# A change to a kernel

A Trainium2 kernel in raw Bass. Each change is traced through the code before it is run; then its result is given, and at the end why.

## The inputs

From the reference program:

~~~python
D_MODEL = 2048
BATCH = 1
SEQ = 256
DEPTH = 1
CHUNK = 64
N_META = 16
Q_BLOCK = 128
N_BRANCH = 2
BRANCH_WIDTH = D_MODEL // 2
HD_A = 128
H_A = BRANCH_WIDTH // HD_A
KV_A = H_A // 2
ROT_A = HD_A // 4
H_IDX = D_MODEL // 128
D_IDX = 64
ROT_IDX = D_IDX // 4
TOPK_MAX = 256
DK_B = 128
H_B = BRANCH_WIDTH // DK_B
DV_B = BRANCH_WIDTH // H_B
ROPE_THETA = 500000.0
EPS = 1e-6
SPLIT_SIZES = (H_A * HD_A, KV_A * HD_A, KV_A * HD_A, BRANCH_WIDTH,
               H_IDX * D_IDX, D_IDX, H_IDX,
               H_B * DK_B, H_B * DK_B, H_B * DV_B, BRANCH_WIDTH,
               N_BRANCH * D_MODEL)
N_IN = sum(SPLIT_SIZES)
GRID_W = 64
CTX_LEN = 256
D_MIX = D_MODEL
HEAD_DIM = 128
NA_WIDTH = D_MIX // 2
NA_HEADS = NA_WIDTH // HEAD_DIM
NA_KH = 8
NA_KW = 16
FN_WIDTH = D_MIX // 4
FN_GROUPS = 4
FN_GROUP_DIM = FN_WIDTH // FN_GROUPS
HY_WIDTH = D_MIX - NA_WIDTH - FN_WIDTH
HY_ORDER = 2
HY_BANDS = 16
HY_EMB = 1 + 2 * HY_BANDS
HY_FILTER_HIDDEN = 64
HY_FAST_DECAY = 0.3
def setup_inputs(seed=0):
    out = dict(first_inputs(seed))
    for name, value in second_inputs(seed + 1).items():
        if name != "x":
            out[name + "_2"] = value
    return out
def setup_inputs(seed=0):
    import zlib
    import numpy as np
    out = dict(_drawn_inputs(seed))
    spreads = {}
    factors = {'hgrn_lb_logits': 8.0,
     'norm_g': 4.465,
     'q_norm_g': 8.0,
     'k_norm_g': 8.0,
     'idx_k_norm_g': 8.0,
     'hgrn_out_norm_g': 21.387,
     'norm1_g_2': 39.354,
     'norm2_g_2': 38.294,
     'na_rpb_2': 200.0,
     'hy_conv_b_2': 200.0,
     'hy_b1_2': 8.0,
     'hy_b2_2': 8.0,
     'hy_freq_2': 8.0,
     'hy_bias_2': 37.088,
     'mix_norm_g_2': 200.0,
     'ffn_conv_b_2': 54.655,
     'final_norm_g_2': 20.584}
    for name, (base, spread) in spreads.items():
        noise = np.random.default_rng([zlib.crc32(name.encode()), seed]).standard_normal(out[name].shape)
        drawn = base * np.exp(spread * noise) if base else spread * noise
        out[name] = jnp.asarray(drawn.astype(out[name].dtype))
    for name, factor in factors.items():
        out[name] = (out[name] * factor).astype(out[name].dtype)
    return out
~~~

## The kernel

This version passes the check below. Parts that the changes do not touch are left out, as marked.

~~~python
import concourse.bass as bass
from concourse import mybir
from contextlib import ExitStack
import numpy as np
D = 2048
KT = D // 128
SEQ = 256
META = 16
T = META + SEQ
TOPK = 64
EPS = 1e-6
NEG = -1e30
GONE = -3e38
UC = 256
CW = 1024
RW = 2 * CW
RING = 4
MEM = 544
C_QA, C_KA, C_VA, C_ZA, C_QI, C_KI = 0, 1024, 1536, 2048, 3072, 4096
C_WI, C_QB, C_FB, C_IB, C_ZB, C_G = 4160, 4176, 5200, 6224, 7248, 8272
V_ADAB, V_NG, V_N1 = 0, 96, 112
V_N2, V_C, V_CC, V_HCW, V_HCB, V_MIX = 128, 144, 160, 176, 212, 224
V_QN, V_KN, V_ON, V_LB, V_FCB, V_FCW2 = 240, 241, 242, 243, 259, 303
V_FCW0, V_FCW1, V_IK, V_END = 347, 391, 435, 436
PHASES = [("FB", "Tall", 4), ("QB", "Tx", 4), ("IB", "Tall", 4), ("QI", "Tx", 4), ("K", "K", 1), ("KA", "Tall", 2),
          ("QA", "Tx", 4), ("VA", "Tall", 2), ("ZB", "Tx", 4), ("ZA", "Tx", 4), ("GA", "Tx", 8), ("GB", "Tx", 8),
          ("E", "BR", 8), ("F", "T", 8),
          ("G", "T", 4), ("H", "N2", 4), ("IH", "T", 6), ("IF", "T", 2), ("J", "N2", 4), ("IQ", "T", 8),
          ("OA", "T8", 8), ("OB", "T8", 8),
          ("L", "T", 44), ("M0", "DN", 11), ("M1", "DN", 11)]
U0, NU, UNITS, C0, CHUNK = {}, {}, [], [], []
for _n, _k, _c in PHASES:
    U0[_n] = len(UNITS)
    NU[_n] = _c
    for _i in range(_c):
        C0.append(len(CHUNK))
        CHUNK += [(len(UNITS), _q) for _q in range(2 if _k == "T8" else 4)]
        UNITS.append((_n, _k, _i))
CHUNKS = len(CHUNK)
C0.append(CHUNKS)
START = {_n: C0[U0[_n]] for _n in U0}
FF = 5632
SECTIONS = 6
SH1, SC1, G1, SH2, SC2, G2 = range(SECTIONS)
ADA_PE, ADA_AT, ADA_SLOT, ADA_HALF, ADA_SUM = 32, {}, {}, {}, {}
def ada_tile_at(u, off, sum_at=None):
    n = len(ADA_SLOT)
    pair = CHUNK[C0[u]:C0[u + 1]][-1][1] == 1
    ADA_AT[u + pair, 0 if pair else 1] = n
    ADA_SLOT[n] = C0[u] + off
    if n >= ADA_PE:
        ADA_HALF[C0[u] + off] = n, 0
        ADA_HALF[C0[u] + off + 1] = n, 1
        ADA_SUM[n] = (sum_at, sum_at + 1024) if isinstance(sum_at, int) else sum_at
for _u in range(1, 33):
    ada_tile_at(_u, -1)
for _n in ("GB", "E"):
    for _u in range(0, 8, 2):
        ada_tile_at(U0[_n] + _u, -2, 2048)
for _u in range(8):
    ada_tile_at(U0["F"] + _u, -2, 20480)
for _u in range(8):
    ada_tile_at(U0["G"] + _u, -2, 24320)
for _u in range(7):
    ada_tile_at(U0["IH"] + _u, -2 if _u else 0, 10240)
ada_tile_at(U0["J"], -2, 4096)
for _u in (2, 3):
    ada_tile_at(U0["J"] + _u, -2, 6144)
for _u, _off in enumerate((2, 1, 0)):
    ada_tile_at(U0["IQ"] + _u, _off, 8192)
for _u, _off in enumerate((2, 1, 0, -2, -2)):
    ada_tile_at(U0["IQ"] + 3 + _u, _off, (21504, 20480))
for _u in range(0, 12, 2):
    ada_tile_at(U0["OA"] + _u, -2, (21504, 20480))
for _u in range(1, 32, 2):
    ada_tile_at(U0["L"] + _u, -2, 22528)
HOP_F, HOP_IH, HOP_J, FIRST_J, HOP_IQ, HOP_Y = 40, 56, 63, 64, 66, 69
CLOSE = [(0, 15, SH1, ADA_SLOT[15]), (16, 31, SC1, ADA_SLOT[31]), (32, 47, G1, START["F"] + 30), (48, 63, SH2, START["J"] + 8),
         (64, 79, SC2, START["OB"] + 6), (80, 95, G2, ADA_SLOT[95] + 4)]
CLOSE_AT = {_c[3]: _k for _k, _c in enumerate(CLOSE)}
PE_TILE = {ADA_SLOT[_n]: _n for _n in range(ADA_PE)}
FIRST_TILE = {_c[0]: _k for _k, _c in enumerate(CLOSE)}
def ada_done(n):
    return 2 * (n - ADA_PE) + 2
ENTRY, RELEASE, LOADED = {}, [], []
for _u, (_n, _k, _i) in enumerate(UNITS):
    for _h in range((C0[_u + 1] - C0[_u]) // 2):
        ENTRY["w", _u, _h] = len(RELEASE)
        RELEASE.append(("split_lo", C0[_u] + 2 * _h + 2))
        LOADED.append((3 if _k == "K" else 1) + (LOADED[-RING] if len(LOADED) >= RING else 0))
        if (_u, _h) in ADA_AT:
            ENTRY["ada", ADA_AT[_u, _h]] = len(RELEASE)
            _n = ADA_AT[_u, _h]
            RELEASE.append(("ada_mm", _n + 1) if _n < ADA_PE else ("ada_acc", ada_done(_n)))
            LOADED.append(1 + (LOADED[-RING] if len(LOADED) >= RING else 0))
TURN_AT = {(U0["IB"] + 1 + _n // 2, 2 * (_n % 2)): _n for _n in range(8)}
TURN_AT.update({(U0["VA"] + 1 + _n // 2, 2 * (_n % 2)): 8 + _n for _n in range(4)})
CONV_AT = {(U0["IH"] + 1 + _n // 2, 2 * (_n % 2)): _n for _n in range(12)}
PL_AT, _k = {}, 0
for _s in range(4, 15):
    _m = 2 if _s % 2 == 0 and _s < 14 else 1
    PL_AT[_s] = list(range(_k, _k + _m))
    _k += _m
S_SIG, S_F, S_LN, S_ONE, S_SCAN, S_DIST, S_QB, S_LV = 16, 17, 19, 20, 21, 29, 32, 34
S_BEXP, S_KD, S_KDT, S_OUT = 64, 68, 74, 84
S_NK, S_IX, S_TOP, S_IX1, S_TOP1, S_AT, S_Y = 92, 121, 129, 133, 141, 146, 167
S_CQ, S_CX, S_X1, S_SIN = START["E"] + 10, START["F"] + 3, START["G"] + 6, START["G"] + 2
S_G2 = CLOSE[5][3] + 3
S_FIL = START["IH"] + 1
S_Z = START["IF"] + 3
S_HN = START["J"] + 12
S_FD = START["J"] + 12
S_FLIP = START["IQ"] + 9
S_FH = START["IQ"] + 14
NA_AT = {a: START["IQ"] + 16 + a + (4 if a >= 12 else 0) for a in range(16)}
NA_OF = {s: a for a, s in NA_AT.items()}
S_NN = START["OA"] + 7
def evacuated(u, p):
    return (u - p) // 2 + 1 if u >= p else 0
def program(nc, A, out):
    F32, F32R, I32 = mybir.dt.float32, mybir.dt.float32r, mybir.dt.int32
    ACT = mybir.ActivationFunctionType
    ALU = mybir.AluOpType
    AX = mybir.AxisListType.X
    ctx = ExitStack()
    with ctx:
        top = [MEM]
        def at(name, shape, offset, dt=F32):
            return nc.alloc_sbuf_tensor_at(name, shape, dt, offset=4 * offset)
        def sb(name, shape, dt=F32):
            t = at(name, shape, top[0], dt)
            top[0] += -(-int(np.prod(shape[1:])) // 8) * 8
            return t
        sems = {}
        def S(name):
            if name not in sems:
                sems[name] = ctx.enter_context(nc.semaphore(name))
            return sems[name]
        raw = [sb(f"raw{i}", [128, RW]) for i in range(RING)]
        whi = [sb(f"whi{i}", [128, CW], F32R) for i in range(4)]
        wlo = [sb(f"wlo{i}", [128, CW], F32R) for i in range(4)]
        phi = sb("phi", [128, KT, T], F32R)
        plo = sb("plo", [128, KT, T], F32R)
        base = top[0]
        arena = sb("arena", [128, 29496])
        r_hi = at("r_hi", [128, KT, T], base + 18576, F32R)
        r_lo = at("r_lo", [128, KT, T], base + 22928, F32R)
        y_hi = at("y_hi", [128, KT, 256], base + 12288, F32R)
        y_lo = at("y_lo", [128, KT, 256], base + 23696, F32R)
        c_hi = at("c_hi", [128, KT, 256], base + 4096, F32R)
        c_lo = at("c_lo", [128, KT, 256], base + 8192, F32R)
        o_hi = at("o_hi", [128, 8, 256], base + 25856, F32R)
        o_lo = [at("o_lo0", [128, 4, 256], base + 27904, F32R), at("o_lo1", [128, 4, 256], base + 17408, F32R)]
        dhi = at("dhi", [128, 8, 256], base + 24576, F32R)
        dlo = at("dlo", [128, 8, 256], base + 26624, F32R)
        ident = sb("ident", [128, 128])
        mean1 = sb("mean1", [128, 128])
        cols = sb("cols", [128, V_END])
        ptmp = sb("ptmp", [128, 2, T])
        stat = sb("stat", [128, 64])
        small = sb("small", [128, 128])
        modL = sb("modL", [128, 96])
        modC = sb("modC", [128, 32])
        gains = sb("gains", [128, 48])
        cst = sb("cst", [128, 16, 32])
        ones32 = sb("ones32", [128, 32])
        ps = [ctx.enter_context(nc.psum_tensor(f"ps{i}", [128, 512], F32)) for i in range(8)]
        def R(a, *shape):
            n = int(np.prod(shape))
            v = arena[:, a:a + n]
            return v.rearrange("p (a b) -> p a b", a=shape[0]) if len(shape) == 2 else v
        def RA(a, *shape):
            return R(21300 + a, *shape)
        def rx(v, n):
            return v.rearrange("p (a b) -> p a b", a=n)
# ... lines 176 to 201 left out
        KD = R(10368, 8, 144)
        KDT = R(14592, 2, 256)
# ... lines 204 to 209 left out
        L, P, PT = R(13920, 2, T), R(14464, 3, T), R(15280, 2, 384)
# ... lines 211 to 228 left out
        AB = R(8192, 4, 512)
# ... lines 230 to 243 left out
        U = R(22784, 48, 64)
# ... lines 245 to 255 left out
        w_o = A["w_out"].rearrange("l (kt p) n -> p (l kt) n", p=128)
        w_ada = A["ada_w_2"].rearrange("l (kt p) n -> p (l kt) n", p=128)
        w_in2 = A["w_in_2"].rearrange("l (kt p) n -> p (l kt) n", p=128)
        w_o2 = A["w_out_2"].rearrange("l (kt p) n -> p (l kt) n", p=128)
        w_up = A["ffn_w_up_2"].rearrange("l (kt p) n -> p (l kt) n", p=128)
        w_dn = A["ffn_w_down_2"].rearrange("l (kt p) n -> p (l kt) n", p=128)
        def chunk_of(c):
            u, q = CHUNK[c]
            w = 576 if UNITS[u][1] == "K" else CW
            e = ENTRY["w", u, q // 2]
            return u, q, w, e, raw[e % RING][:, w * (q % 2):w * (q % 2) + w]
        def slots(first, last=None):
            last = last or first
            return range(START[first], C0[U0[last] + NU[last]])
        def wait_evacs(eng, u):
            for p in range(2):
                eng.wait_ge(S(f"gemm_free{p}"), evacuated(u, p))
        NQ = [(k_a[:, T * i:T * i + T], T, 1) for i in range(4)] + [(kiT, T, 3)] + \
             [(q_a[:, 512 * i:512 * i + 512], 512, 2) for i in range(4)] + [(q_i[:, 512 * i:512 * i + 512], 512, 0) for i in range(4)]
        NNORM = 9
        def rope_of(c):
            chunk, w, kind = NQ[c]
            tab = rope_i if kind in (0, 3) else rope_a
            if w == T:
                cs = [tab[:, i, :] for i in range(2)]
                sh = chunk
            else:
                cs = [tab[:, i, META:T].unsqueeze(1).to_broadcast([128, 2, 256]) for i in range(2)]
                sh = rx(chunk, 2)
            gain = {1: cols[:, V_KN:V_KN + 1], 2: cols[:, V_QN:V_QN + 1], 3: cols[:, V_IK:V_IK + 1], 0: None}[kind]
            return chunk, w, sh, cs, gain, perm[:, 1 if kind in (0, 3) else 0, :]
        block = ctx.enter_context(nc.Block())
        @block.sync
        def _(sp):
            sp.dma_start(cols[:, :], A["vecT"]).then_inc(S("vec_in"), 16)
            def load_x(g):
                sp.dma_start(xT[:, 4 * g:4 * g + 4, :], A["xT"][:, 4 * g:4 * g + 4, :]).then_inc(S(f"x_in{g}"), 16)
            load_x(0)
            load_x(1)
            def slot_free(e):
                if e >= RING:
                    name, n = RELEASE[e - RING]
                    sp.wait_ge(S(name), n)
            def load(src, u, c, k0=0):
                for h in range((C0[u + 1] - C0[u]) // 2):
                    e = ENTRY["w", u, h]
                    slot_free(e)
                    dst = rx(raw[e % RING][:, :], 8)
                    if e == 0:
                        for k in (0, 4):
                            sp.dma_start(dst[:, k:k + 4, :], src[:, k:k + 4, c:c + UC]).then_inc(S("loaded0" if k else "first_in"), 16)
                            load_x(3 if k else 2)
                    else:
                        sp.dma_start(dst, src[:, k0 + 8 * h:k0 + 8 * h + 8, c:c + UC]).then_inc(S(f"loaded{e % RING}"), 16)
                    load_ada(u, h)
            def load_ada(u, h):
                if (u, h) in ADA_AT:
                    n = ADA_AT[u, h]
                    e = ENTRY["ada", n]
                    slot_free(e)
                    sp.dma_start(raw[e % RING][:, :].unsqueeze(1), w_ada[:, n % 16:n % 16 + 1, D * (n // 16):D * (n // 16) + D])\
                        .then_inc(S(f"loaded{e % RING}"), 16)
            def load_down(u, kt, c):
                for h in range(2):
                    e = ENTRY["w", u, h]
                    slot_free(e)
                    sp.dma_start(rx(raw[e % RING][:, :], 2), w_dn[:, kt + 2 * h:kt + 2 * h + 2, c:c + 1024])\
                        .then_inc(S(f"loaded{e % RING}"), 16)
            load(w_in, 0, C_FB)
            load(w_in, 1, C_FB + UC)
            sp.dma_start(ident[:, :], A["k_id"]).then_inc(S("id_in"), 16)
            sp.dma_start(R(15104, 1024).bitcast(I32), A["k_lvl"]).then_inc(S("hg_in"), 16)
            sp.dma_start(rst, A["k_rst"]).then_inc(S("hg_in"), 16)
            sp.dma_start(perm, A["k_perm"]).then_inc(S("rope_in"), 16)
# ... lines 330 to 332 left out
                load(w_in, U0["FB"] + i, C_FB + UC * i)
            sp.dma_start(adm, A["k_adm"]).then_inc(S("adm_in"), 16)
            for name, c0 in (("QB", C_QB), ("IB", C_IB), ("QI", C_QI)):
                for i in range(4):
                    load(w_in, U0[name] + i, c0 + UC * i)
            u = U0["K"]
            for h in range(2):
                e = ENTRY["w", u, h]
                slot_free(e)
                kv = raw[e % RING][:, 0:1152].rearrange("p (kt n) -> p kt n", n=144)
                for d, c, n in ((0, C_KI, 64), (64, C_KI, 64), (128, C_WI, 16)):
                    sp.dma_start(kv[:, :, d:d + n], w_in[:, 8 * h:8 * h + 8, c:c + n]).then_inc(S(f"loaded{e % RING}"), 16)
                load_ada(u, h)
            for name, c0 in (("KA", C_KA), ("QA", C_QA), ("VA", C_VA), ("ZB", C_ZB), ("ZA", C_ZA), ("GA", C_G), ("GB", C_G + 2048)):
                for i in range(NU[name]):
                    load(w_in, U0[name] + i, c0 + UC * i)
            for i in range(8):
                load(w_br, U0["E"] + i, UC * i)
                if i == 1:
                    sp.wait_ge(S("y_lo_set"), 4)
                    sp.dma_start(ctxT, A["ctxT"]).then_inc(S("x_in0"), 16)
                    sp.dma_start(x1T[:, 0:8, :], A["xT"][:, 0:8, META:T]).then_inc(S("xt_in"), 16)
            for i in range(8):
                load(w_o, U0["F"] + i, UC * i)
                if i == 1:
                    sp.wait_ge(S("ada_acc"), ada_done(HOP_F))
                    sp.dma_start(x1T[:, 8:16, :], A["xT"][:, 8:16, META:T]).then_inc(S("xt_in"), 16)
                if i == 4:
# ... lines 361 to 413 left out
            for c in range(2):
                for i in range(11):
                    load_down(U0[f"M{c}"] + i, 4 * i, 1024 * c)
            for t in range(2):
                sp.wait_ge(S("final"), t + 1)
                sp.dma_start(out.rearrange("b (t p) n -> t p (b n)", p=128)[t], x2[:, t, :]).then_inc(S("out"), 16)
            sp.wait_ge(S("out"), 32)
        @block.gpsimd
        def _(pool):
            nc.gpsimd.memset(mean1[:, :], 1.0 / 128).then_inc(S("cst_zero"), 1)
            nc.gpsimd.memset(cst[:, :, :], 0.0).then_inc(S("cst_zero"), 1)
            nc.gpsimd.memset(ones32[:, :], 1.0).then_inc(S("cst_zero"), 1)
            pool.wait_ge(S("pl_lo"), 16)
            nc.gpsimd.memset(attn, 0.0).then_inc(S("hg_zero"), 1)
            nc.gpsimd.memset(Qt, 0.0).then_inc(S("hg_zero"), 1)
            nc.gpsimd.memset(Kt, 0.0).then_inc(S("hg_zero"), 1)
        @block.scalar
        def _(act):
            own_n = {}
            def own(name):
                own_n[name] = own_n.get(name, 0) + 1
                act.wait_ge(S(name), own_n[name])
            n_chain = [0]
            def chain(ins):
                n_chain[0] += 1
                ins.then_inc(S("act_chain"), 1)
                act.wait_ge(S("act_chain"), n_chain[0])
            def hi(c):
                u, q, w, e, src = chunk_of(c)
                if c < 2:
                    act.wait_ge(S("loaded0" if c else "first_in"), 16)
                elif q % 2 == 0:
                    act.wait_ge(S(f"loaded{e % RING}"), 16 * LOADED[e])
                if c >= 4:
                    act.wait_ge(S("mm"), c - 3)
                nc.scalar.activation(whi[c % 4][:, 0:w], src, ACT.Copy).then_inc(S("split_hi"), 1)
            def down_hi(u):
                i = u - U0["M0"]
                if i < 11:
                    wait_evacs(act, U0["L"] + min(4 * i + 3, 43))
                if i >= 2:
                    act.wait_ge(S("mm"), C0[u - 1])
                k = 4 * (u % 2)
                nc.scalar.activation(dhi[:, k:k + 4, :], rx(actT[:, 1024 * (i % 11):1024 * (i % 11) + 1024], 4), ACT.Copy)\
                    .then_inc(S("dn_hi"), 1)
            epsc = small[:, 0:1]
            def ev_T(u, dst, n):
                p = u % 2
                act.wait_ge(S("mm"), C0[u + 1])
                for h in range(2):
                    c = nc.scalar.activation(dst[:, n * h:n * h + n], ps[2 * p + h][:, 0:n], ACT.Copy)
                c.then_inc(S(f"gemm_free{p}"), 1)
            def ev_N(u, dst, i):
                p = u % 2
                act.wait_ge(S("mm"), C0[u + 1])
                for t in range(2):
                    c = nc.scalar.activation(dst[:, t, UC * i:UC * i + UC], ps[2 * p + t][:, 0:UC], ACT.Copy)
                c.then_inc(S(f"gemm_free{p}"), 1)
            def evacuate(u):
                name, _, i = UNITS[u]
                p = u % 2
                if name == "QB":
                    if i == 0:
                        act.wait_ge(S("pl_lo"), 16)
                    ev_T(u, q_b[:, 512 * i:512 * i + 512], 256)
                elif name in ("IB", "VA"):
                    k = 2 * i + (8 if name == "VA" else 0)
                    act.wait_ge(S("mm"), C0[u + 1])
                    if k >= 1:
                        act.wait_ge(S("vt_tp"), k)
# ... lines 484 to 488 left out
                elif name == "K":
                    act.wait_ge(S("mm"), C0[u + 1])
                    nc.scalar.activation(kiT[:, :], ps[2 * p][:, 0:T], ACT.Copy)
                    nc.scalar.activation(wiT[0:16, :], ps[2 * p + 1][0:16, 0:256], ACT.Copy).then_inc(S(f"gemm_free{p}"), 1)
# ... lines 493 to 517 left out
                elif name == "IH":
                    if i >= 2:
                        act.wait_ge(S("hy_tp"), 2 * i - 2)
                    act.wait_ge(S("mm"), C0[u + 1])
                    for h in range(2):
                        j = 2 * i + h
# ... lines 524 to 530 left out
                elif name == "IQ":
                    if i == 0:
                        act.wait_ge(S("ys"), 4)
                    if i == 1:
                        act.wait_ge(S("ada_acc"), ada_done(HOP_IQ))
                    k = 2048 * (i % 2) + 512 * (i // 2)
                    ev_T(u, qkT[:, k:k + 512], 256)
                elif name == "J":
                    if i == 0:
                        act.wait_ge(S("ada_acc"), ada_done(HOP_J))
                    ev_N(u, v2, i)
            def glu_mid(u):
                p = u % 2
                i = u - U0["L"]
                if i % 2 == 0:
                    act.wait_ge(S("mm"), C0[u + 1])
                    for h in range(2):
                        if u - 1 >= U0["L"]:
# ... lines 549 to 555 left out
            def tokens_of(n):
                dst, k = (v_b, n) if n < 8 else (v_a, n - 8)
                act.wait_ge(S("vt_tp"), n + 1)
                nc.scalar.activation(dst[0:META, 0, 128 * k:128 * k + 128], ps[6][0:META, 0:128], ACT.Copy)
                nc.scalar.activation(dst[:, 1:3, 128 * k:128 * k + 128], rx(ps[6][:, 128:384], 2), ACT.Copy).then_inc(S("vt_tok"), 1)
            def slot(c):
                u, q = CHUNK[c]
                name, _, i = UNITS[u]
                if q == 0 and u + 1 < len(UNITS) and UNITS[u + 1][1] == "DN":
                    down_hi(u + 1)
                if c + 4 < CHUNKS:
                    hi(c + 4)
                if c + 1 == C0[u + 1]:
                    if name == "L":
                        glu_mid(u)
                    else:
                        evacuate(u)
                if c in CLOSE_AT:
                    k = CLOSE_AT[c]
                    if k < 2:
                        act.wait_ge(S("ada_mm"), CLOSE[k][1] + 1)
                    else:
                        act.wait_ge(S("ada_sum"), k - 1)
                    act.wait_ge(S("ada_tp"), k)
                    nc.scalar.activation(ada_rows[k], ps[7][:, :], ACT.Copy).then_inc(S("ada_copied"), 1)
            def silu(z):
                nc.scalar.activation(z, z, ACT.Silu).then_inc(S("z_silu"), 1)
# ... lines 583 to 622 left out
            def square(c):
                chunk, w, *_ = rope_of(c)
                if c >= 2:
                    act.wait_ge(S("nk_mean"), c - 1)
                nc.scalar.activation(sq[:, c % 2, 0:w], chunk, ACT.Square).then_inc(S("nk_sq"), 1)
# ... lines 628 to 677 left out
            def raw_planes(g):
                act.wait_ge(S(f"x_in{g}"), 16)
                for kt in range(4 * g, 4 * g + 4):
                    nc.scalar.activation(r_hi[:, kt, :], xT[:, kt, :], ACT.Copy, scale=cols[:, V_NG + kt:V_NG + kt + 1]).then_inc(S("raw_hi"), 1)
            def row_squares(g):
                nc.scalar.activation(sqs[:, 4 * g:4 * g + 4, :], xT[:, 4 * g:4 * g + 4, :], ACT.Square).then_inc(S("x_sq"), 1)
# ... lines 684 to 699 left out
            for i in range(2):
                nc.scalar.activation(cst[:, :, i], cols[:, V_C + 16 * i:V_C + 16 * i + 16], ACT.Silu).then_inc(S("cst_set"), 1)
            for c in slots("FB", "GB"):
                slot(c)
                u, q = CHUNK[c]
                if c == 3:
                    act.wait_ge(S("x_mean"), 1)
                    nc.scalar.activation(root0, ps[4][:, 0:T], ACT.Sqrt, scale=128.0 / D, bias=epsc).then_inc(S("x_root"), 1)
                for kt in PL_AT.get(c, []):
# ... lines 709 to 718 left out
            def context(s):
# ... lines 720 to 726 left out
                if s == S_CQ + 8:
                    act.wait_ge(S("x_mean"), 2)
                    nc.scalar.activation(rootc, ps[4][:, 0:256], ACT.Sqrt, scale=128.0 / D, bias=epsc).then_inc(S("x_root"), 1)
                kt = s - S_CX
# ... lines 731 to 735 left out
            def squares(s, k, first, sqx, total):
                u, q = CHUNK[s]
                i = u - U0[first] - 1
                if q == 0 and 0 <= i < 8:
                    act.wait_ge(S(f"gemm_free{(u - 1) % 2}"), evacuated(u - 1, (u - 1) % 2))
                    if i >= 3:
                        act.wait_ge(S("sq_add"), 3 + 7 * k + i - 2)
                    nc.scalar.activation(sqx[:, i % 2, :] if i else total, R(512 * i, 512), ACT.Square).then_inc(S("res_sq"), 1)
            def root(k, dst):
                act.wait_ge(S("res_mean"), k + 1)
                nc.scalar.activation(dst, ps[6][:, 0:256], ACT.Sqrt, scale=128.0 / D, bias=epsc).then_inc(S("res_root"), 1)
            def stream_hi(k, kt, shift):
                act.wait_ge(S("res_tmp"), 16 * k + kt + 1)
                nc.scalar.activation(phi[:, kt, 0:256], ptmp[:, kt % 2, 0:256], ACT.Identity, bias=shift).then_inc(S("res_hi"), 1)
# ... lines 750 to 764 left out
            def tokens_of_hyena(n):
                act.wait_ge(S("hy_tp"), n + 1)
                if n == 0:
                    act.wait_ge(S("ada_acc"), ada_done(HOP_IH))
                nc.scalar.activation(u_tok[:, :, 128 * n:128 * n + 128], rx(ps[6][:, 0:256], 2), ACT.Copy).then_inc(S("hy_tok"), 1)
            def row_norm(i, src, n, scr):
                k = 7 + i
                nc.scalar.activation(scr, src, ACT.Square, accum_out=stat[:, k:k + 1]).then_inc(S("row_sq"), 1)
                act.wait_ge(S("row_sq"), i + 1)
                nc.scalar.activation(stat[:, 20 + k:21 + k], stat[:, k:k + 1], ACT.Sqrt, scale=1.0 / n, bias=epsc).then_inc(S("row_root"), 1)
# ... lines 775 to 800 left out
            def pair_hi(g, kt, dst, bank):
                act.wait_ge(S("mix_tp"), g + 1)
                if g >= 1:
                    act.wait_ge(S("mix_lo"), g)
                if g == 0:
                    act.wait_ge(S("flipped"), 6)
                for j in range(2):
                    nc.scalar.activation(ptmp2[:, 256 * j:256 * j + 256], ps[bank][:, 256 * j:256 * j + 256], ACT.Copy,
                                         scale=cols[:, V_MIX + kt + j:V_MIX + kt + j + 1]).then_inc(S("mix_tmp"), 1)
                act.wait_ge(S("mix_tmp"), 2 * g + 2)
                nc.scalar.activation(dst, rx(ptmp2, 2), ACT.Copy).then_inc(S("mix_hi"), 1)
# ... lines 812 to 879 left out
        def _(dve):
            own_n = {}
            def own(name):
                own_n[name] = own_n.get(name, 0) + 1
                dve.wait_ge(S(name), own_n[name])
            n_chain = [0]
            def chain(ins):
                n_chain[0] += 1
                ins.then_inc(S("dve_chain"), 1)
                dve.wait_ge(S("dve_chain"), n_chain[0])
# ... lines 890 to 892 left out
            def lo(c):
                u, q, w, e, src = chunk_of(c)
                dve.wait_ge(S("split_hi"), c + 1)
                v.tensor_tensor(wlo[c % 4][:, 0:w], src, whi[c % 4][:, 0:w].bitcast(F32), ALU.subtract).then_inc(S("split_lo"), 1)
            def down_lo(u):
                i = u - U0["M0"]
                k = 4 * (u % 2)
                dve.wait_ge(S("dn_hi"), i + 1)
                v.tensor_tensor(dlo[:, k:k + 4, :], rx(actT[:, 1024 * (i % 11):1024 * (i % 11) + 1024], 4),
                                dhi[:, k:k + 4, :].bitcast(F32), ALU.subtract).then_inc(S("dn_lo"), 1)
            def raw_planes(g):
                for kt in range(4 * g, 4 * g + 4):
                    dve.wait_ge(S("raw_hi"), kt + 1)
                    v.scalar_tensor_tensor(r_lo[:, kt, :], xT[:, kt, :], cols[:, V_NG + kt:V_NG + kt + 1], r_hi[:, kt, :].bitcast(F32),
                                           ALU.mult, ALU.subtract).then_inc(S("raw_lo"), 1)
            def first_planes(s):
                for kt in PL_AT.get(s - 1, []):
                    dve.wait_ge(S("pl_hi"), kt + 1)
                    v.tensor_tensor(plo[:, kt, :], xT[:, kt, :], phi[:, kt, :].bitcast(F32), ALU.subtract).then_inc(S("pl_lo"), 1)
                for kt in PL_AT.get(s, []):
                    dve.wait_ge(S("raw_lo"), kt + 1)
                    v.scalar_tensor_tensor(xT[:, kt, :], xT[:, kt, :], cols[:, V_NG + kt:V_NG + kt + 1], inv0, ALU.mult, ALU.mult)\
                        .then_inc(S("pl_tmp"), 1)
            def forget(u, i):
                p = u % 2
                if i == 0:
                    dve.wait_ge(S("x_root"), 1)
                    chain(v.reciprocal(inv0, root0))
                dve.wait_ge(S("mm"), C0[u + 1])
                for h in range(2):
                    m = v.tensor_tensor(f_flat[:, T * (2 * i + h):T * (2 * i + h) + T], ps[2 * p + h][:, 0:T], inv0, ALU.mult)
                m.then_inc(S(f"gemm_free{p}"), 1)
            def ada_half(c, n, half):
                e = ENTRY["ada", n]
                if half == 0:
                    dve.wait_ge(S(f"loaded{e % RING}"), 16 * LOADED[e])
                if n == ADA_PE:
                    dve.wait_ge(S("at_qk"), 16)
                elif n == HOP_F:
                    dve.wait_ge(S("x_mean"), 2)
                elif n == CLOSE[3][0]:
                    dve.wait_ge(S("mm"), START["F"])
                elif n == HOP_IH:
                    dve.wait_ge(S("mm"), START["IH"])
                elif n == HOP_IQ:
                    dve.wait_ge(S("fl_mm"), 2)
                elif n == HOP_Y and half == 1:
                    dve.wait_ge(S("mix_tp"), 2)
                x = raw[e % RING][:, 1024 * half:1024 * half + 1024]
                by = cst[:, n % 16, 0:1]
                total = R(ADA_SUM[n][half], 1024)
                if n in FIRST_TILE:
                    t = v.tensor_scalar(total, x, by, None, ALU.mult)
                else:
                    dve.wait_ge(S("ada_acc"), ada_done(n) - 3 + half)
                    t = v.scalar_tensor_tensor(total, x, by, R(ADA_SUM[n - 1][half], 1024), ALU.mult, ALU.add)
                t.then_inc(S("ada_acc"), 1)
            def modulation(k):
                sec = CLOSE[k][2]
                dve.wait_ge(S("ada_tp"), k + 1)
                t = ps[7][:, :].rearrange("p (q j c) -> p j q c", q=4, j=4)
# ... lines 954 to 965 left out
            def merge(u, i):
                p = u % 2
                dve.wait_ge(S("mm"), C0[u + 1])
                dve.wait_ge(S("g_sig"), i + 1)
                for h in range(2):
# ... lines 971 to 978 left out
            def resid(u, i):
                p = u % 2
                dve.wait_ge(S("mm"), C0[u + 1])
                if i % 4 == 0:
                    dve.wait_ge(S("xt_in"), 16 + 4 * i)
                for h in range(2):
                    c = x1T[:, 2 * i + h, :]
                    m = v.tensor_tensor(c, c, ps[2 * p + h][:, 0:256], ALU.add)
                m.then_inc(S(f"gemm_free{p}"), 1)
            def resid2(u, i):
                p = u % 2
                dve.wait_ge(S("mm"), C0[u + 1])
                for h in range(2):
                    kt = 2 * i + h
                    c = x1T[:, kt, :]
                    m = v.scalar_tensor_tensor(c, ps[2 * p + h][:, 0:256], modL[:, 16 * G1 + kt:16 * G1 + kt + 1], c, ALU.mult, ALU.add)
                m.then_inc(S(f"gemm_free{p}"), 1)
# ... lines 996 to 1009 left out
            def glu(u, i):
# ... lines 1011 to 1022 left out
                else:
                    dve.wait_ge(S("gelu"), i // 2 + 1)
                    dve.wait_ge(S("mm"), C0[u + 1])
                    for h in range(2):
                        m = v.tensor_tensor(actT[:, 256 * (i - 1) + 256 * h:256 * (i - 1) + 256 * h + 256], cgt[:, h, :], ps[2 * p + h][:, 0:256], ALU.mult)
                    m.then_inc(S(f"gemm_free{p}"), 1)
            def slot(c):
                u, q = CHUNK[c]
                name, _, i = UNITS[u]
                if q == 0 and u + 1 < len(UNITS) and UNITS[u + 1][1] == "DN":
                    down_lo(u + 1)
                if c + 4 < CHUNKS:
                    lo(c + 4)
                if c + 1 == C0[u + 1]:
                    if name == "FB":
                        forget(u, i)
                    elif name == "E":
                        merge(u, i)
                    elif name == "F":
                        resid(u, i)
                    elif name in ("OA", "OB"):
                        resid2(u, i)
                    elif name == "IH":
                        convolve(u, i)
                    elif name == "L":
                        glu(u, i)
                if c in ADA_HALF:
                    ada_half(c, *ADA_HALF[c])
                k = CLOSE_AT.get(c - 2)
                if k is not None and CLOSE[k][2] != G2:
                    modulation(k)
            l0, l1 = cols[:, V_LB:V_LB + 8], cols[:, V_LB + 8:V_LB + 16]
            def halves(t, m):
                return t.rearrange("p (n two m) -> p n two m", two=2, m=m)
            def distance_right(l):
                m = 64 >> l
                bv, ev = halves(bx, m), halves(dist, m)
                anc = bv[:, :, 0, m - 1:m].to_broadcast([128, 2048 // (2 * m), m])
                v.tensor_tensor(ev[:, :, 1, :], bv[:, :, 1, :], anc, ALU.subtract)
            def distance_left(l):
                m = 64 >> l
                bv, ev = halves(bx, m), halves(dist, m)
                anc = bv[:, :, 0, m - 1:m].to_broadcast([128, 2048 // (2 * m), m])
                v.tensor_tensor(ev[:, :, 0, :], anc, bv[:, :, 0, :], ALU.subtract).then_inc(S("lv_diff"), 1)
            def level_operands(l):
                m = 64 >> l
                dve.wait_ge(S("lv_exp"), l + 1)
                if l >= 1:
                    dve.wait_ge(S("lv_mm"), 4 * l)
                Kv = Kt.rearrange("p (h n two m) -> p h n two m", h=8, two=2, m=m)
                kv = f_b[:, :, META:T].rearrange("p h (n two m) -> p h n two m", two=2, m=m)
                e4 = dist.rearrange("p (h n two m) -> p h n two m", h=8, two=2, m=m)
                v.tensor_tensor(halves(Qt, m)[:, :, 1, :], halves(q_b, m)[:, :, 1, :], halves(dist, m)[:, :, 1, :], ALU.mult)
                v.tensor_tensor(Kv[:, :, :, 0, :], kv[:, :, :, 0, :], e4[:, :, :, 0, :], ALU.mult).then_inc(S("lv_qk"), 1)
                own("lv_qk")
            def level_select(l, g):
                dve.wait_ge(S("lv_mm"), 4 * l + g + 1)
                w = slice(512 * g, 512 * g + 512)
                if l >= 1:
                    dve.wait_ge(S("lv_sel"), 4 * (l - 1) + g + 1)
                v.copy_predicated(rx(attn[:, w], 4), lvl[:, l, :].unsqueeze(1).to_broadcast([128, 4, 128]), rx(ps[4 + g % 2][:, :], 4))\
                    .then_inc(S("lv_sel"), 1)
# ... lines 1085 to 1230 left out
            def add_squares(g):
                dve.wait_ge(S("x_sq"), g + 1)
                chain(v.tensor_tensor(sq0, sq0, R(8448 + 4 * T * g, 4 * T), ALU.add))
# ... lines 1234 to 1272 left out
            def inverse(k, dst, src):
                dve.wait_ge(S("res_root"), k + 1)
                chain(v.reciprocal(dst, src))
            def sums(s, k, first, sqx, total):
                u, q = CHUNK[s]
                i = u - U0[first] - 1
                if q == 0 and 1 <= i < 8:
                    dve.wait_ge(S("res_sq"), 8 * k + i + 1)
                    v.tensor_tensor(total, total, sqx[:, i % 2, :], ALU.add).then_inc(S("sq_add"), 1)
                    own("sq_add")
                    if i == 7:
                        v.tensor_tensor(total[:, 0:256], total[:, 0:256], total[:, 256:512], ALU.add).then_inc(S("sum_T"), 1)
            def stream_tmp(kt, gain, inv):
                v.scalar_tensor_tensor(ptmp[:, kt % 2, 0:256], x1T[:, kt, :], gain, inv, ALU.mult, ALU.mult).then_inc(S("res_tmp"), 1)
            def stream_lo(k, kt, shift):
                dve.wait_ge(S("res_hi"), 16 * k + kt + 1)
                v.scalar_tensor_tensor(plo[:, kt, 0:256], ptmp[:, kt % 2, 0:256], shift, phi[:, kt, 0:256].bitcast(F32), ALU.add, ALU.subtract)\
                    .then_inc(S("res_lo"), 1)
                dve.wait_ge(S("res_lo"), 16 * k + kt + 1)
            MAGIC, TWO_PI_HI = 12582912.0, 6.28125
# ... lines 1293 to 1319 left out
            def spectrum(o, m):
                K = Ksp[o]
# ... lines 1322 to 1336 left out
            def hyena(s):
                for o in range(2):
                    k = s - S_Z - 8 * o
                    if 0 <= k < 2:
                        spectrum(o, k)
                    t = k - 5
                    if 0 <= t < 2:
                        dve.wait_ge(S("yt_mm"), 2 * o + t + 1)
                        v.tensor_tensor(u_tok[:, t, 0:512], ps[4 + t][:, :], u_tok[:, t, 512 * (o + 1):512 * (o + 2)], ALU.mult)\
                            .then_inc(S("z1" if o == 0 else "hy_out"), 1)
            def row_normed(i, dst, src):
                k = 7 + i
                dve.wait_ge(S("row_root"), i + 1)
                chain(v.reciprocal(stat[:, 40 + k:41 + k], stat[:, 20 + k:21 + k]))
                v.tensor_scalar(dst, src, stat[:, 40 + k:41 + k], None, ALU.mult).then_inc(S("y2_set"), 1)
            def pair_lo(g, dst, hi_plane):
                dve.wait_ge(S("mix_hi"), g + 1)
                v.tensor_tensor(dst, rx(ptmp2, 2), hi_plane.bitcast(F32), ALU.subtract).then_inc(S("mix_lo"), 1)
# ... lines 1355 to 1431 left out
            def x3(c, t):
                for nb in range(2):
                    w = slice(1024 * c + 512 * nb, 1024 * c + 512 * nb + 512)
                    chain(v.tensor_tensor(t_out, ps[4 * (1 - c) + 2 * t + nb][:, :], g2b[:, w], ALU.mult))
                    v.tensor_tensor(x2[:, t, w], x2[:, t, w], t_out, ALU.add).then_inc(S("x3"), 1)
                    own("x3")
# ... lines 1438 to 1466 left out
        def _(pe):
            mm = nc.tensor.matmul
            def chunk(c):
# ... lines 1470 to 1485 left out
                if kind in ("Tall", "Tx", "T", "T8", "K", "BR"):
                    cc = {"Tall": slice(0, T), "Tx": slice(META, T), "K": slice(0, T)}.get(kind, slice(0, 256))
                    n = 144 if kind == "K" else UC
                    for h in range(2):
# ... lines 1490 to 1495 left out
                        for k4 in range(4):
                            kt = 4 * q + k4
                            k = slice(n * k4 + 128 * h, n * k4 + 128 * h + m)
                            if u == 0 and h == 0:
                                pe.wait_ge(S("raw_lo"), kt + 1)
                            st, en = kt == 0, c + 1 == C0[u + 1] and k4 == 3
                            if kind == "BR":
                                st, en = kt % 8 == 0, kt % 8 == 7
# ... lines 1504 to 1506 left out
                            l = mm(o, wl[:, k], xk, start=False, stop=en)
                elif kind == "DN":
                    kd = 4 * p + q
                    for t in range(2):
# ... lines 1511 to 1519 left out
                else:
                    for k4 in range(4):
                        kt = 4 * q + k4
                        k = slice(UC * k4, UC * k4 + UC)
                        for t in range(2):
                            tt = slice(128 * t, 128 * t + 128)
                            o = ps[2 * p + t][:, 0:UC]
                            mm(o, xh[:, kt, tt], wh[:, k], start=kt == 0, stop=False)
                            mm(o, xl[:, kt, tt], wh[:, k], start=False, stop=False)
                            l = mm(o, xh[:, kt, tt], wl[:, k], start=False, stop=kt == KT - 1)
                l.then_inc(S("mm"), 1)
            def ada_tile(n):
                e = ENTRY["ada", n]
                if n == 0:
                    pe.wait_ge(S("cst_set"), 2)
                if n in FIRST_TILE and n:
                    pe.wait_ge(S("mod_set"), FIRST_TILE[n])
                pe.wait_ge(S(f"loaded{e % RING}"), 16 * LOADED[e])
                for j in range(4):
                    l = mm(ps[7][32 * j:32 * j + 32, :], cst[:, n % 16, :], raw[e % RING][:, 512 * j:512 * j + 512],
                           start=n % 16 == 0, stop=n % 16 == 15)
                l.then_inc(S("ada_mm"), 1)
            def slot(c):
                u, q = CHUNK[c]
                chunk(c)
                k = CLOSE_AT.get(c - 2)
                if k is not None and CLOSE[k][2] != G2:
                    pe.wait_ge(S("id_in"), 16)
                    pe.wait_ge(S("ada_copied"), k + 1)
                    for j in range(4):
                        l = nc.tensor.transpose(ps[7][:, 128 * j:128 * j + 128], ada_rows[k][:, 128 * j:128 * j + 128], ident[:, :])
                    l.then_inc(S("ada_tp"), 1)
                if c in PE_TILE:
                    ada_tile(PE_TILE[c])
                k = CLOSE_AT.get(c)
                if k is not None and k >= 2:
                    n = CLOSE[k][1]
                    pe.wait_ge(S("ada_acc"), ada_done(n))
                    pe.wait_ge(S("mod_set"), k)
                    if k == 3:
                        pe.wait_ge(S("ys"), 4)
                    if k == 4:
                        pe.wait_ge(S("att_out"), 32)
                    for j in range(4):
                        l = mm(ps[7][32 * j:32 * j + 32, :], ones32[:, :], R(ADA_SUM[n][j // 2] + 512 * (j % 2), 512), start=True, stop=True)
                    l.then_inc(S("ada_sum"), 1)
            def to_tokens(n):
                u = (U0["IB"] if n < 8 else U0["VA"] - 4) + n // 2
                pe.wait_ge(S(f"gemm_free{u % 2}"), evacuated(u, u % 2))
                if n >= 1:
                    pe.wait_ge(S("vt_tok"), n)
                if n == 8:
                    pe.wait_ge(S("wi_set"), 1)
                x = vT[:, n % 2, :]
                nc.tensor.transpose(ps[6][0:META, 0:128], x[:, 0:META], ident[:, :])
                nc.tensor.transpose(ps[6][:, 128:256], x[:, META:144], ident[:, :])
                nc.tensor.transpose(ps[6][:, 256:384], x[:, 144:T], ident[:, :]).then_inc(S("vt_tp"), 1)
# ... lines 1577 to 1683 left out
            for c in slots("FB", "GB"):
# ... lines 1685 to 1689 left out
                if c == 3:
                    pe.wait_ge(S("sum_T"), 1)
                    mm(ps[4][:, 0:T], mean1[:, :], R(8448, T), start=True, stop=True).then_inc(S("x_mean"), 1)
                u, q = CHUNK[c]
                if (u, q) in TURN_AT:
# ... lines 1695 to 1704 left out
            def context(s):
                if s == S_CQ + 8:
                    pe.wait_ge(S("sum_T"), 2)
                    mm(ps[4][:, 0:256], mean1[:, :], sq_c[:, 0, 0:256], start=True, stop=True).then_inc(S("x_mean"), 1)
            def mean(k, total):
                pe.wait_ge(S("sum_T"), k + 3)
                mm(ps[6][:, 0:256], mean1[:, :], total[:, 0:256], start=True, stop=True).then_inc(S("res_mean"), 1)
# ... lines 1712 to 1745 left out
            def hyena_tokens(n):
                pe.wait_ge(S("cv_all"), n + 1)
                if n >= 1:
                    pe.wait_ge(S("hy_tok"), n)
                else:
                    pe.wait_ge(S("res_root"), 1)
                nc.tensor.transpose(ps[6][:, 0:128], cv[:, n % 4, 0:128], ident[:, :])
                nc.tensor.transpose(ps[6][:, 128:256], cv[:, n % 4, 128:256], ident[:, :]).then_inc(S("hy_tp"), 1)
# ... lines 1754 to 1908 left out
def constants():
    f = np.float32
    K = {"k_id": np.eye(128, dtype=f)}
# ... lines 1912 to 1949 left out
    F = np.concatenate([c, s], 1)
    K["k_F"] = np.ascontiguousarray(F.reshape(2, 128, 512).transpose(1, 0, 2)).astype(f)
    G = 2 * F.T / 512
# ... lines 1953 to 1958 left out
    CS = np.stack([np.cos(d), np.sin(d)]) / np.sqrt(256 * 128)
    K["k_CS"] = np.ascontiguousarray(CS.reshape(4, 128, 256).transpose(1, 0, 2)).astype(f)
    L = 256
# ... lines 1962 to 1980 left out
    K["k_col"] = np.tile(np.where(ok, f(0), f(NEG)), (2, 1)).astype(f)
    return K
_INS = ["w_in", "w_branch", "w_out", "ada_w_2", "ada_b_2", "w_in_2", "na_rpb_2", "hy_w1_2", "hy_b1_2", "hy_w2_2", "hy_b2_2",
        "hy_w3_2", "hy_freq_2", "hy_bias_2", "w_out_2", "ffn_w_up_2", "ffn_w_down_2", "final_norm_g_2"]
def columns(inputs):
    def tiles(n, k):
        return np.asarray(inputs[n]).reshape(-1, k).T
    xt = np.concatenate([np.asarray(inputs["meta_tokens"]), np.asarray(inputs["x"])[0]], 0)
    vec = [tiles(n, 128) for n in ("ada_b_2", "norm_g", "norm1_g_2", "norm2_g_2", "c_2", "c_ctx_2", "hy_conv_w_2", "hy_conv_b_2",
                                   "mix_norm_g_2", "q_norm_g", "k_norm_g", "hgrn_out_norm_g", "hgrn_lb_logits", "ffn_conv_b_2")]
    fcw = tiles("ffn_conv_w_2", 128)
    ik = tiles("idx_k_norm_g", 64)
    vec += [fcw[:, 88:132], fcw[:, 0:44], fcw[:, 44:88], np.concatenate([ik, ik], 0)]
    return {"vecT": np.ascontiguousarray(np.concatenate(vec, 1)),
            "xT": np.ascontiguousarray(xt.reshape(T, KT, 128).transpose(2, 1, 0)),
            "ctxT": np.ascontiguousarray(np.asarray(inputs["ctx_2"])[0].reshape(SEQ, KT, 128).transpose(2, 1, 0))}
def kernel(**inputs):
# ... lines 1998 to 2006 left out
    for n, a in given.items():
        arrays[n + "_dram"] = a
        aps[n] = nc.dram_tensor(n + "_dram", a.shape, _mybir.dt.from_np(a.dtype), kind="ExternalInput").ap()
    o = nc.dram_tensor("out_dram", (1, SEQ, D), _mybir.dt.float32, kind="ExternalOutput").ap()
# ... lines 2011 to 2014 left out
~~~

## The check

Each version is built for the chip and then run in the instruction-level simulator with its race detector on. The run must end, and the outputs must be finite and agree with the reference within bounds. A version can fail by a data race, a semaphore race, a deadlock, NaN or inf, wrong values, a read of memory that it has not written, or a refusal by the build. The simulator fills memory that was never written with NaN and refuses most reads of bytes that still belong to an earlier tile. The race detector takes semaphore waits and drains, with what follows from them, as order. Queue order serves between TensorE's matmuls and transposes, except in the row-tile case below; on another engine it does not order a compute instruction's write after an earlier compute instruction's read, whatever the distance. It also counts as data races, when nothing orders them, two engines on one PSUM bank and 32-partition quadrant, reads included; two matmuls from different row tiles of one tiling mode into one bank and quadrant; and two Pool instructions in which different Q7 cores both read or both write the same 16 partitions, the cores being counted from each operand's start partition. A wait on an engine's compute instruction covers its earlier compute instructions. Most reads of SBUF or PSUM bytes last written under another tensor's name are refused, padding included.

## Change 1, to the kernel above

~~~diff
--- before.py
+++ after.py
@@ -14,7 +14,7 @@
 UC = 256
 CW = 1024
 RW = 2 * CW
-RING = 4
+RING = 3
 MEM = 544
 C_QA, C_KA, C_VA, C_ZA, C_QI, C_KI = 0, 1024, 1536, 2048, 3072, 4096
 C_WI, C_QB, C_FB, C_IB, C_ZB, C_G = 4160, 4176, 5200, 6224, 7248, 8272
@@ -42,11 +42,9 @@
 FF = 5632
 SECTIONS = 6
 SH1, SC1, G1, SH2, SC2, G2 = range(SECTIONS)
-ADA_PE, ADA_AT, ADA_SLOT, ADA_HALF, ADA_SUM = 32, {}, {}, {}, {}
+ADA_PE, ADA_SLOT, ADA_HALF, ADA_SUM = 32, {}, {}, {}
 def ada_tile_at(u, off, sum_at=None):
     n = len(ADA_SLOT)
-    pair = CHUNK[C0[u]:C0[u + 1]][-1][1] == 1
-    ADA_AT[u + pair, 0 if pair else 1] = n
     ADA_SLOT[n] = C0[u] + off
     if n >= ADA_PE:
         ADA_HALF[C0[u] + off] = n, 0
@@ -88,11 +86,6 @@
         ENTRY["w", _u, _h] = len(RELEASE)
         RELEASE.append(("split_lo", C0[_u] + 2 * _h + 2))
         LOADED.append((3 if _k == "K" else 1) + (LOADED[-RING] if len(LOADED) >= RING else 0))
-        if (_u, _h) in ADA_AT:
-            ENTRY["ada", ADA_AT[_u, _h]] = len(RELEASE)
-            _n = ADA_AT[_u, _h]
-            RELEASE.append(("ada_mm", _n + 1) if _n < ADA_PE else ("ada_acc", ada_done(_n)))
-            LOADED.append(1 + (LOADED[-RING] if len(LOADED) >= RING else 0))
 TURN_AT = {(U0["IB"] + 1 + _n // 2, 2 * (_n % 2)): _n for _n in range(8)}
 TURN_AT.update({(U0["VA"] + 1 + _n // 2, 2 * (_n % 2)): 8 + _n for _n in range(4)})
 CONV_AT = {(U0["IH"] + 1 + _n // 2, 2 * (_n % 2)): _n for _n in range(12)}
@@ -137,6 +130,7 @@
                 sems[name] = ctx.enter_context(nc.semaphore(name))
             return sems[name]
         raw = [sb(f"raw{i}", [128, RW]) for i in range(RING)]
+        tile = sb("tile", [128, RW])
         whi = [sb(f"whi{i}", [128, CW], F32R) for i in range(4)]
         wlo = [sb(f"wlo{i}", [128, CW], F32R) for i in range(4)]
         phi = sb("phi", [128, KT, T], F32R)
@@ -307,14 +301,6 @@
                             load_x(3 if k else 2)
                     else:
                         sp.dma_start(dst, src[:, k0 + 8 * h:k0 + 8 * h + 8, c:c + UC]).then_inc(S(f"loaded{e % RING}"), 16)
-                    load_ada(u, h)
-            def load_ada(u, h):
-                if (u, h) in ADA_AT:
-                    n = ADA_AT[u, h]
-                    e = ENTRY["ada", n]
-                    slot_free(e)
-                    sp.dma_start(raw[e % RING][:, :].unsqueeze(1), w_ada[:, n % 16:n % 16 + 1, D * (n // 16):D * (n // 16) + D])\
-                        .then_inc(S(f"loaded{e % RING}"), 16)
             def load_down(u, kt, c):
                 for h in range(2):
                     e = ENTRY["w", u, h]
@@ -342,7 +328,6 @@
                 kv = raw[e % RING][:, 0:1152].rearrange("p (kt n) -> p kt n", n=144)
                 for d, c, n in ((0, C_KI, 64), (64, C_KI, 64), (128, C_WI, 16)):
                     sp.dma_start(kv[:, :, d:d + n], w_in[:, 8 * h:8 * h + 8, c:c + n]).then_inc(S(f"loaded{e % RING}"), 16)
-                load_ada(u, h)
             for name, c0 in (("KA", C_KA), ("QA", C_QA), ("VA", C_VA), ("ZB", C_ZB), ("ZA", C_ZA), ("GA", C_G), ("GB", C_G + 2048)):
                 for i in range(NU[name]):
                     load(w_in, U0[name] + i, c0 + UC * i)
@@ -423,10 +408,23 @@
             nc.gpsimd.memset(mean1[:, :], 1.0 / 128).then_inc(S("cst_zero"), 1)
             nc.gpsimd.memset(cst[:, :, :], 0.0).then_inc(S("cst_zero"), 1)
             nc.gpsimd.memset(ones32[:, :], 1.0).then_inc(S("cst_zero"), 1)
+            def load_tile(n):
+                if n == 0:
+                    pool.wait_ge(S("mm"), 1)
+                elif n <= ADA_PE:
+                    pool.wait_ge(S("ada_mm"), n)
+                else:
+                    pool.wait_ge(S("ada_acc"), ada_done(n - 1))
+                nc.gpsimd.dma_start(tile[:, :].unsqueeze(1), w_ada[:, n % 16:n % 16 + 1, D * (n // 16):D * (n // 16) + D])\
+                    .then_inc(S("ada_in"), 16)
+            for n in range(4):
+                load_tile(n)
             pool.wait_ge(S("pl_lo"), 16)
             nc.gpsimd.memset(attn, 0.0).then_inc(S("hg_zero"), 1)
             nc.gpsimd.memset(Qt, 0.0).then_inc(S("hg_zero"), 1)
             nc.gpsimd.memset(Kt, 0.0).then_inc(S("hg_zero"), 1)
+            for n in range(4, 96):
+                load_tile(n)
         @block.scalar
         def _(act):
             own_n = {}
@@ -923,9 +921,8 @@
                     m = v.tensor_tensor(f_flat[:, T * (2 * i + h):T * (2 * i + h) + T], ps[2 * p + h][:, 0:T], inv0, ALU.mult)
                 m.then_inc(S(f"gemm_free{p}"), 1)
             def ada_half(c, n, half):
-                e = ENTRY["ada", n]
                 if half == 0:
-                    dve.wait_ge(S(f"loaded{e % RING}"), 16 * LOADED[e])
+                    dve.wait_ge(S("ada_in"), 16 * (n + 1))
                 if n == ADA_PE:
                     dve.wait_ge(S("at_qk"), 16)
                 elif n == HOP_F:
@@ -938,7 +935,7 @@
                     dve.wait_ge(S("fl_mm"), 2)
                 elif n == HOP_Y and half == 1:
                     dve.wait_ge(S("mix_tp"), 2)
-                x = raw[e % RING][:, 1024 * half:1024 * half + 1024]
+                x = tile[:, 1024 * half:1024 * half + 1024]
                 by = cst[:, n % 16, 0:1]
                 total = R(ADA_SUM[n][half], 1024)
                 if n in FIRST_TILE:
@@ -1529,14 +1526,13 @@
                             l = mm(o, xh[:, kt, tt], wl[:, k], start=False, stop=kt == KT - 1)
                 l.then_inc(S("mm"), 1)
             def ada_tile(n):
-                e = ENTRY["ada", n]
                 if n == 0:
                     pe.wait_ge(S("cst_set"), 2)
                 if n in FIRST_TILE and n:
                     pe.wait_ge(S("mod_set"), FIRST_TILE[n])
-                pe.wait_ge(S(f"loaded{e % RING}"), 16 * LOADED[e])
+                pe.wait_ge(S("ada_in"), 16 * (n + 1))
                 for j in range(4):
-                    l = mm(ps[7][32 * j:32 * j + 32, :], cst[:, n % 16, :], raw[e % RING][:, 512 * j:512 * j + 512],
+                    l = mm(ps[7][32 * j:32 * j + 32, :], cst[:, n % 16, :], tile[:, 512 * j:512 * j + 512],
                            start=n % 16 == 0, stop=n % 16 == 15)
                 l.then_inc(S("ada_mm"), 1)
             def slot(c):
~~~

### Trace

1. Hunks in order.
 - `RING = 3`: three `raw` buffers; `loaded0..2`.
 - `ADA_AT` and its `pair` line go; `ADA_SLOT`, `ADA_HALF`, `ADA_SUM` stay.
 - Ada entries leave `ENTRY`, `RELEASE`, `LOADED`.
 - New buffer `tile`, [128, 2048] fp32, after the three `raw`.
 - `load_ada` and its two calls on the sync queue go.
 - Pool gets `load_tile`: loads 0 to 3 before the `pl_lo` wait, 4 to 95 after the memsets; new semaphore `ada_in`.
 - `ada_half` (DVE) and `ada_tile` (PE, `ps[7]`) wait on `ada_in` and read `tile`.

2. Space. Before: 4 × 2048 words of `raw`; after: 3 × 2048 plus 2048. Every later offset, `base` included, is unchanged. The total in words: 544 + 8192 + 8192 (`whi`, `wlo`) + 8704 (`phi`, `plo`) + 29496 + 256 + 440 + 544 + 64 + 128 + 96 + 32 + 48 + 512 + 32 = 57280, or 229120 bytes of 229376. No growth.

3. Is there room for a DMA from Pool? The printed Pool block had only memsets, so this DMA is a new kind here. The Trainium skill's SBUF page puts the software descriptor rings in an SBUF carveout, 16 KiB per partition by default. The allocations start at byte 2176 and end 256 bytes short of the top, so a 16 KiB carveout would not fit beside them. Whatever size is configured is set in `kernel`, partly left out; 2176 bytes are kept below `raw0`. One tile load has 128 rows of 8 KiB, and the DMA page counts 9 read and 9 write descriptors per engine for a 1 MiB, 128-partition load, which is this size; at 16 bytes each that is modest. The printed lines show no refusal, but this point stays uncertain.

4. Operands of the new DMA: `tile[:, :].unsqueeze(1)` is [128, 1, 2048], the source `w_ada[:, n % 16:n % 16 + 1, ...]` is the same shape, fp32 to fp32. DRAM to SBUF from Pool is legal. For n = 95: row 15, columns 10240 to 12288, inside six sections of 2048.

5. Tile count: 32 + 8 (GB, E) + 8 (F) + 8 (G) + 7 (IH) + 1 + 2 (J) + 3 + 5 (IQ) + 6 (OA) + 16 (L) = 96. `range(4)` plus `range(4, 96)` gives 96 loads.

6. Can a load overwrite a tile still being read? Load 0 waits for `mm` 1; nobody has read `tile`. Load 1 waits `ada_mm` 1, attached to the last of tile 0's four matmuls. Load 32 (`n <= ADA_PE`) waits `ada_mm` 32, tile 31's matmuls. Load 33 waits `ada_acc` at `ada_done(32)` = 2, both halves of tile 32. Load 60 waits `ada_done(59)` = 56, and load 95 waits `ada_done(94)` = 126; tile 94's halves are increments 125 and 126. Write-after-read is closed every time.

7. Can a reader start early, or different DMAs meet one wait? Tile n's reader waits `ada_in` at 16(n+1). Load n+1 is issued only after tile n was consumed, hence after that wait passed, so one load at most is in flight. The DMA page's warning about two in-flight DMAs sharing a semaphore does not apply. Half 1 follows half 0 on DVE and shares its wait.

8. Does Pool block on something that waits for it? Tile 0 is at slot C0[1]−1 = 3; load 0 needs only chunk 0. Tiles 1, 2, 3 are at slots 7, 11, 15. Load 3 needs `ada_mm` 3, from slot 11, and goes out before `pool.wait_ge(S("pl_lo"), 16)`. The last `pl_lo` comes from DVE `first_planes` at slot 15, whose `PL_AT` work runs over 4 to 14. PE at slot 15 has load 3 already issued, so no circle. Load 4 is needed at slot 19; it follows three memsets that wait only on `pl_lo`. The memsets keep their own waits and are not held past slot 15.

9. Later spacing: IQ tiles sit three chunks apart (offsets 2, 1, 0); each load waits only for the previous tile's halves, which DVE executes first. The DVE hop waits (`at_qk`, `fl_mm`, `mix_tp`) are untouched and none is on Pool's loads. Tight spacing costs time only.

10. The weight ring. `LOADED[-RING]` now reaches entry e−3, the earlier user of `raw[e % 3]`. Entry 0 uses `first_in` and one `loaded0`, so entry 3 waits `loaded0` at 32. Entry 3 first waits `RELEASE[0]` = `split_lo` 2; chunks 0 and 1 both come from entry 0. K entries have three DMAs and add 3. `split_lo` follows `split_hi` for the same chunk, so both readers are covered.

11. Does the sync queue stall sooner at the start? Formerly the ada entry inside `load(w_in, 1, ...)` was entry 4, which also waited `split_lo` 2 before the `ident` load. Now entry 3 waits it in the same `load(w_in, 1, ...)`, ahead of its own weight load and so one load sooner. The `x` loads are issued before or inside entry 0, ahead of it. No new circle there.

12. Do removed sync waits drop an order that later arena loads needed? Formerly entries ran u h0, u h1, ada u, u+1 h0, u+1 h1: u+1 h1 waited u h0's release, and it does now. u+2 h0 waited tile u's release; now it waits u h1's `split_lo`, C0[u]+4. That DVE increment is issued at slot C0[u]−1 and rests on `mm` C0[u] through `hi`. The old PE release was the tile after chunk C0[u]−1, one instruction group further. In the DVE phase the release was a DVE instruction, mostly at slot C0[u]−2 and the next, on the engine whose `split_lo` is awaited. Where units carry no tile the new ring is stricter. Explicit waits such as `y_lo_set` 4 and `ada_done(HOP_F)` = 18 guard the printed arena loads. Lines 361 to 413 are left out.

13. `ada_done(40)` at F i == 1: tile 40 runs at C0[F]−2 and −1, while F unit 2's first split is needed only at slot C0[F]+4. No deadlock.

14. Forecast: the riskiest access is the refill of the single `tile`, closed by `pool.wait_ge(S("ada_mm"), n)` and `pool.wait_ge(S("ada_acc"), ada_done(n - 1))`. No fault was found; the remaining doubts are the descriptor carveout and unseen sync loads. A pass is expected.

Verdict before the run: it passes the check (chance of passing: 77 in 100).

### Result

The version passed the check. It also gave the right result on a Trainium2 chip.

## Why change 1 passed

A near version deadlocked:

~~~text
DeadlockException: Deadlock detected!
simulate(): machine quiescent with 42 timeline(s) still parked — deadlock:
  core 0 I-1074: parked on SemWait { wait: SyncWait { sync_type: semaphore, id: 132, ant_name: Some("x_mean"), wait_mode: sem_ge_imm, wait_value: Some(1), wait_reg: None }, receive_overhead_ns: 8 }
  core 0 I-113: parked on SemWait { wait: SyncWait { sync_type: semaphore, id: 109, ant_name: Some("split_lo"), wait_mode: sem_ge_imm, wait_value: Some(10), wait_reg: None }, receive_overhead_ns: 0 }
[cut]
~~~

From that version to this one:

~~~diff
--- before.py
+++ after.py
@@ -411,5 +411,5 @@
             def load_tile(n):
                 if n == 0:
-                    pool.wait_ge(S("x_mean"), 1)
+                    pool.wait_ge(S("mm"), 1)
                 elif n <= ADA_PE:
                     pool.wait_ge(S("ada_mm"), n)
~~~

The likeliest place to break was the first load of the single `tile`. Tile 0 belongs to PE slot 3 (`ADA_SLOT[0]` = C0[1] − 1), where `ada_tile(0)` waits `ada_in` 16. Pool issues load 0 after `pool.wait_ge(S("mm"), 1)`, and chunk 0 supplies that three chunks earlier, so no circle forms.

The near version waited `pool.wait_ge(S("x_mean"), 1)`. PE makes that increment in the block `if c == 3:`. The call of `slot(c)` falls in left-out lines, but the deadlock fits it coming first: PE then waits in `ada_tile(0)` for a load that waits for a matmul later in PE's own queue.

I-1074 is parked on `x_mean` 1; both Pool and ACT wait for that value, so its owner is only likely one of them. I-113, on `split_lo` 10, is likely the sync queue's entry 7, whose release is entry 4 (unit 2, half 0: 8 + 2). Chunk 9 is split at slot 5, which ACT does not reach while it waits for `x_mean` at slot 3.

Refills are kept apart by `pool.wait_ge(S("ada_mm"), n)` and `pool.wait_ge(S("ada_acc"), ada_done(n - 1))`; readers wait `16 * (n + 1)`. These rules come from the code; the circle also from the message.

The trace in hindsight. The forecast was right. Step 8 decided it: "load 0 needs only chunk 0", with tiles 0 to 3 at slots 3, 7, 11 and 15. Steps 6 and 7 closed the reuse of `tile`.

Step 9 is false in "IQ tiles sit three chunks apart": the eight sit at offsets 2, 5, 8, 14, 17, 20, 22 and 26 from `START["IQ"]`, so the gaps are 3, 3, 6, 3, 3, 2, 4. The closest pair runs its halves in consecutive slots; its conclusion still holds, since load n waits only for tile n − 1.

Step 3's doubt about a Pool DMA beside the allocations is settled by the accepted build and the right chip result. Step 12 rested partly on left-out sync lines; the check found no race there.

To carry over. When loads move to another queue with one buffer, check that the first load's wait, if the consumer engine makes the increment, is met by an instruction that precedes, in that engine's own queue, the consumer's wait for that load. Then check that each refill waits for the last reader of the previous tile.
